# A change to a kernel

A Trainium2 kernel in Tile. Each change is traced through the code before it is run; then its result is given, and at the end why.

## The reference

~~~python
import numpy as np
def setup_inputs():
    n_experts, capacity, hidden, expert_hidden = 8, 256, 512, 2048
    return {
        "x": np.random.randn(n_experts, capacity, hidden).astype(np.float32),
        "w1": np.random.randn(n_experts, hidden, expert_hidden).astype(np.float32),
        "w2": np.random.randn(n_experts, expert_hidden, hidden).astype(np.float32),
        "b1": np.random.randn(n_experts, expert_hidden).astype(np.float32),
        "b2": np.random.randn(n_experts, hidden).astype(np.float32),
    }
def reference(x: np.ndarray, w1: np.ndarray, w2: np.ndarray,
              b1: np.ndarray, b2: np.ndarray) -> np.ndarray:
    h = np.matmul(x, w1) + b1[:, np.newaxis, :]
    h = np.maximum(h, 0)
    return (np.matmul(h, w2) + b2[:, np.newaxis, :]).astype(np.float32)
import numpy as _np_drawn
_drawn = setup_inputs
def setup_inputs():
    _np_drawn.random.seed(5911908)
    return _drawn()
~~~

## The kernel

This version passes the check below.

~~~python
from contextlib import ExitStack
import concourse.bass as bass
import concourse.tile as tile
from concourse import bass_utils, mybir
from concourse._compat import with_exitstack
@with_exitstack
def kernel_body(
    ctx: ExitStack,
    tc: tile.TileContext,
    x: bass.AP,
    w1: bass.AP,
    w2: bass.AP,
    b1: bass.AP,
    b2: bass.AP,
    out: bass.AP,
):
    nc = tc.nc
    fp32 = mybir.dt.float32
    fp16 = mybir.dt.float16
    relu = mybir.ActivationFunctionType.Relu
    PE = mybir.EngineType.PE
    E, T, H = x.shape
    M = w1.shape[2]
    P = 128
    nTB = T // P
    nKC = H // P
    nJ = M // P
    half = nJ // 2
    FIRST = 12
    B = 32
    nB = P // B
    LAG = 3
    NW = 3
    NPH = 4
    GROUPS = {0: 4, 4: 2}
    HALVED = (E - 2, E - 1)
    X_LOADS = {2: 2, 4: 4}
    group_of = {first + i: (first, n) for first, n in GROUPS.items() for i in range(n)}
    def sbuf(name, shape, dtype):
        return ctx.enter_context(nc.sbuf_tensor(name, shape, dtype))
    def sem(name):
        return ctx.enter_context(nc.semaphore(name=name))
    ones1 = sbuf("ones1", [1, P], fp16)
    warm = sbuf("warm", [1, P], fp16)
    b2_sb = sbuf("b2_sb", [1, (LAG + E) * H], fp16)
    b1_rows = sbuf("b1_rows", [E * nB, M // nB], fp32)
    b1T = sbuf("b1T", [P, nJ * B + nB - 1], fp32)
    w1_sb = sbuf("w1_sb", [P, NW * nKC * M], fp16)
    w2_sb = sbuf("w2_sb", [P, NW * nJ * H], fp16)
    xT = sbuf("xT", [P, 2 * nKC * T], fp16)
    hT = sbuf("hT", [P, (LAG + 1) * nJ * T], fp16)
    x32 = [sbuf(f"x32_{e}", [P, nTB, H], fp32) for e in range(2)]
    x16 = {}
    for e in range(2):
        x16[e] = (sbuf(f"x_{e}", [P, nTB, H], fp16), 0, nTB)
    x_group = {}
    for first, n in X_LOADS.items():
        R = n * T // P
        x_group[first] = sbuf(f"x_{first}", [P, R, H], fp16)
        for i in range(n):
            x16[first + i] = (x_group[first], i * (P // n), R)
    results = {}
    for first, n in GROUPS.items():
        t = sbuf(f"out_{first}", [P, n * nTB, H], fp32)
        for i in range(n):
            results[first + i] = t
    results[E - 2], results[E - 1] = x32
    ph = ctx.enter_context(nc.psum_tensor("ph", [P, NPH, H], fp32))
    po = ctx.enter_context(nc.psum_tensor("po", [P, 2 * nTB * H], fp32))
    landed = {}
    def load(engine, key, **kw):
        landed[key] = sem(f"d_{key}")
        engine.dma_start(**kw).then_inc(landed[key], 16)
    s_b1 = sem("b1T")
    s_xT = sem("xT")
    s_ph = sem("ph")
    s_credit = sem("ph_free")
    s_po = sem("po")
    s_out = [sem(f"out{tb}") for tb in range(nTB)]
    s_go = sem("weights")
    s_last = sem("last_stores")
    nc.vector.sem_inc(s_last, 16 * len(HALVED))
    def transposes(e):
        t, p0, R = x16[e]
        n = R // nTB
        if e >= 2:
            first = max(f for f in X_LOADS if f <= e)
            nc.vector.wait_ge(landed[f"x{first}"], 16)
            nc.vector.wait_ge(s_ph, nJ * (e - 1))
        mine = xT[:, e % 2 * nKC * T : (e % 2 + 1) * nKC * T].rearrange("p (kc t) -> p kc t", kc=nKC)
        last = None
        for g in range(T // R // B):
            src = t[p0 + B * g : p0 + B * (g + 1)]
            for b in range(nB):
                block = src[:, :, b * (H // nB) : (b + 1) * (H // nB)].rearrange(
                    "p (n tb) (i kc) -> p tb kc n i", tb=nTB, kc=nKC)
                dst = mine[b * B : (b + 1) * B].rearrange(
                    "p kc (tb g i n) -> p tb g kc n i", tb=nTB, i=B, n=n)
                if n == 1:
                    last = nc.vector.transpose(out=dst[:, :, g, :, 0, :], in_=block[:, :, :, 0, :])
                    continue
                for tb in range(nTB):
                    last = nc.vector.transpose(out=dst[:, tb, g], in_=block[:, tb])
        return last
    nc.vector.memset(ones1[:], 1.0)
    tc.keep_in_program_order(nc.scalar.activation(out=warm[:], in_=ones1[:], func=relu))
    tc.keep_in_program_order(nc.scalar.dma_start(
        out=b1_rows[:], in_=b1.rearrange("e (b i) -> (e b) i", b=nB)))
    for e in range(2):
        nc.sync.dma_start(out=x32[e][:], in_=x[e].rearrange("(p tb) h -> p tb h", tb=nTB))
    nc.vector.tensor_copy(out=x16[0][0][:], in_=x32[0][:])
    transposes(0)
    tc.keep_in_program_order(nc.scalar.copy(out=x16[1][0][:], in_=x32[1][:]))
    section = ctx.enter_context(ExitStack())
    by_hand = section.enter_context(tc.tile_critical(
        sync_engine=mybir.EngineType.SP, no_gpsimd_drain=True))
    def load_x(first):
        n = X_LOADS[first]
        R = n * T // P
        load(nc.gpsimd, f"x{first}", out=x_group[first][:],
             in_=x[first : first + n].rearrange("e (p r) h -> (e p) r h", r=R))
    def load_w1(e):
        if e >= NW:
            nc.gpsimd.wait_ge(s_ph, nJ * (e - NW + 1))
        at = e % NW * nKC * M
        load(nc.gpsimd, f"w1_{e}",
             out=w1_sb[:, at : at + nKC * M].rearrange("p (kc m) -> p kc m", kc=nKC),
             in_=w1[e].rearrange("(p kc) m -> p kc m", kc=nKC))
    def load_w2(e):
        if e >= NW:
            nc.gpsimd.wait_ge(s_po, nTB * (e - NW + 1))
        dst = w2_sb[:, e % NW * nJ * H : (e % NW + 1) * nJ * H].rearrange("p (j h) -> p j h", j=nJ)
        src = w2[e].rearrange("(p j) h -> p j h", j=nJ)
        cuts = (0, FIRST, nJ) if e in HALVED else (0, nJ)
        for lo, hi in zip(cuts, cuts[1:]):
            load(nc.gpsimd, f"w2_{e}_{lo}", out=dst[:, lo:hi], in_=src[:, lo:hi])
    def flush(first):
        n = GROUPS[first]
        for tb in range(nTB):
            nc.gpsimd.wait_ge(s_out[tb], first + n)
        load(nc.gpsimd, f"out{first}", in_=results[first][:],
             out=out[first : first + n].rearrange("e (p r) h -> (e p) r h", r=n * nTB))
    load_w1(0)
    load(nc.gpsimd, "b2", out=b2_sb[:, LAG * H :],
         in_=b2.rearrange("e h -> (e h)").rearrange("(o f) -> o f", o=1))
    for s in range(1, E + LAG - 1):
        if s < E:
            if s in X_LOADS:
                load_x(s)
            load_w1(s)
        if s >= LAG:
            load_w2(s - LAG)
    load_w2(E - 1)
    tc.wait_critical_data_deps()
    for first in GROUPS:
        flush(first)
    nc.vector.sem_inc(s_last, -16 * len(HALVED))
    nc.vector.sem_inc(s_xT, 1)
    for b in range(nB):
        turned = nc.vector.transpose(
            out=b1T[b * B : (b + 1) * B, nB - 1 - b : nB - 1 - b + nJ * B],
            in_=b1_rows[:].rearrange("r (i j) -> r j i", j=nJ),
        )
    turned.then_inc(s_b1, 1)
    def evict(e, tb):
        engine = nc.vector if tb else nc.scalar
        copy = nc.vector.tensor_copy if tb else nc.scalar.copy
        first, n = group_of.get(e, (e, 1))
        rows = P // n
        at = (e - first) * rows
        engine.wait_ge(s_po, nTB * e + tb + 1)
        for k in range(n):
            bank = (e % 2 * nTB + tb) * H
            last = copy(out=results[e][at : at + rows, k * nTB + tb, :],
                        in_=po[k * rows : (k + 1) * rows, bank : bank + H])
        last.then_inc(s_out[tb], 1)
    for s in range(E + LAG):
        if s + 1 < E:
            transposes(s + 1).then_inc(s_xT, 1)
        if s >= LAG:
            evict(s - LAG, 1)
    nc.scalar.wait_ge(s_b1, 1)
    for s in range(E + LAG):
        if s < E:
            split = group_of.get(s, (s, 1))[1]
            if s > LAG:
                nc.scalar.wait_ge(s_po, nTB * (s - LAG))
            for j in range(nJ):
                mine = hT[:, s % (LAG + 1) * nJ * T : (s % (LAG + 1) + 1) * nJ * T]
                bias_at = j * B + s * nB + nB - 1
                nc.scalar.wait_ge(s_ph, nJ * s + j + 1)
                nc.scalar.activation(
                    out=mine.rearrange("p (tb j k i) -> p j tb k i", tb=nTB, j=nJ, k=split)[:, j],
                    in_=ph[:, j % NPH, 0:T].rearrange("p (tb i k) -> p tb k i", tb=nTB, k=split),
                    func=relu,
                    bias=b1T[:, bias_at : bias_at + 1],
                    scale=1.0,
                ).then_inc(s_credit, 1)
        if s >= LAG:
            evict(s - LAG, 0)
    for first in GROUPS:
        nc.scalar.wait_ge(landed[f"out{first}"], 16)
    def go(key, n=1):
        nc.sync.wait_ge(landed[key], 16)
        nc.sync.sem_inc(s_go, n)
    def store(e, p0, p1, engine):
        dst = out[e].rearrange("(p r) h -> p r h", r=nTB)
        engine.dma_start(out=dst[p0:p1], in_=results[e][p0:p1]).then_inc(s_last, 16)
    for s in range(E + LAG):
        if s == 0:
            nc.sync.wait_ge(landed["b2"], 16)
        if s < E:
            nc.sync.wait_ge(s_xT, s + 1)
            go(f"w1_{s}")
        e = s - LAG
        if e >= 2:
            for tb in range(nTB):
                nc.sync.wait_ge(s_out[tb], e - 1)
        if e >= 0 and e not in HALVED:
            go(f"w2_{e}_0", 2 * nTB)
        elif e == E - 2:
            go(f"w2_{e}_0")
            go(f"w2_{e}_{FIRST}", 2 * nTB - 1)
        elif e == E - 1:
            go(f"w2_{e}_0")
            for tb in range(nTB):
                nc.sync.wait_ge(s_out[tb], e)
            store(E - 2, 0, P, nc.sync)
            go(f"w2_{e}_{FIRST}", 2 * nTB - 1)
    for tb in range(nTB):
        nc.sync.wait_ge(s_out[tb], E)
    store(E - 1, 0, P, nc.sync)
    nc.tensor.sem_inc(s_credit, NPH)
    def take(s, n=1):
        nc.tensor.wait_ge(s, n).then_inc(s, -n)
    def at(value, most):
        return nc.tensor.snap(value.with_bounds(min_val=0, max_val=most))
    with nc.Fori(0, E + LAG, 1, engines=[PE]) as s:
        nc.tensor.wait_ge(s_credit, NPH)
        w_at = at(s % NW * (nKC * M), (NW - 1) * nKC * M)
        with nc.tensor.If(s < E):
            x_at = at(s % 2 * (nKC * T), nKC * T)
            take(s_go)
            with nc.Fori(w_at, w_at + nJ, half, engines=[PE]) as w_from:
                w_from = w_from.with_bounds(min_val=0, max_val=(NW - 1) * nKC * M + half)
                for j in range(half):
                    for kc in range(nKC):
                        last = nc.tensor.matmul(
                            ph[:, j % NPH, 0:T],
                            w1_sb[:, bass.ds(w_from + (kc * M + j), P, nJ)],
                            xT[:, bass.ds(x_at + kc * T, T)],
                            start=(kc == 0),
                            stop=(kc == nKC - 1),
                        )
                        if kc == 0:
                            last.wait_op(s_credit, j + 1, "sem-ge")
                    last.then_inc(s_ph, 1)
                nc.tensor.sem_inc(s_credit, -half)
        with nc.tensor.If(s >= LAG):
            t_at = at((s + 1) % (LAG + 1) * (nTB * H), LAG * nTB * H)
            with nc.Fori(t_at, t_at + nTB * H, H, engines=[PE]) as t:
                t = t.with_bounds(min_val=0, max_val=((LAG + 1) * nTB - 1) * H)
                nc.tensor.wait_ge(s_go, 1)
                bank = po[:, bass.ds((t % (2 * nTB * H)).with_bounds(min_val=0, max_val=(2 * nTB - 1) * H), H)]
                nc.tensor.matmul(bank, ones1[:], b2_sb[:, bass.ds(s * H, H)],
                                 start=True, stop=False)
                for j in range(nJ):
                    if j == FIRST:
                        nc.tensor.wait_ge(s_go, 2)
                    last = nc.tensor.matmul(
                        bank,
                        hT[:, bass.ds(t * (nJ * P // H) + j * P, P)],
                        w2_sb[:, bass.ds(w_at + j * H, H)],
                        start=False,
                        stop=(j == nJ - 1),
                    )
                last.then_inc(s_po, 1)
                nc.tensor.sem_inc(s_go, -2)
    section.close()
    landing = nc.sync.nop().wait_op(s_last, 16 * len(HALVED), "sem-ge")
    tc.add_manual_dep(landing.ins, by_hand.name, mybir.DependencyInfo(
        mybir.DependencyClass.NoSync, mybir.DependencyReason.DATA), reason="behind the section")
_INS = ['x', 'w1', 'w2', 'b1', 'b2']
_OUTS = [((8, 256, 512), 'float32')]
def kernel(**inputs):
    import numpy as _np
    import concourse.bacc as _bacc
    import concourse.tile as _tile
    from concourse import mybir as _mybir
    from concourse.bass_utils import run_bass_kernel_spmd as _run
    nc = _bacc.Bacc("TRN2", target_bir_lowering=False, num_devices=1)
    arrays, args = {}, []
    for name in _INS:
        a = _np.ascontiguousarray(inputs[name])
        if a.dtype.kind in "iu":
            a = a.astype(_np.int64)
        arrays[f"in_{name}_dram"] = a
        args.append(nc.dram_tensor(f"in_{name}_dram", a.shape, _mybir.dt.from_np(a.dtype), kind="ExternalInput").ap())
    for i, (shape, dtype) in enumerate(_OUTS):
        dt = _mybir.dt.from_np(_np.dtype(dtype))
        args.append(nc.dram_tensor(f"out_{i}_dram", shape, dt, kind="ExternalOutput").ap())
    with _tile.TileContext(nc) as tc:
        kernel_body(tc, *args)
    r = _run(nc, [arrays], core_ids=[0])
    got = tuple(r.results[0][f"out_{i}_dram"] for i in range(len(_OUTS)))
    return got[0]
~~~

## The check

Each version is built for the chip and then run in the instruction-level simulator with its race detector on. The run must end, and the outputs must be finite and agree with the reference within bounds. A version can fail by a data race, a semaphore race, a deadlock, NaN or inf, wrong values, a read of memory that it has not written, or a refusal by the build. The simulator fills memory that was never written with NaN and refuses most reads of bytes that still belong to an earlier tile. Tile gives a tile its slot at its first write; tiles of one tag take their slots in the order in which the code first writes them, while other ready work may be reordered; a deadlock over slots is found when the kernel is built.

## Change 1, to the kernel above

~~~diff
--- before.py
+++ after.py
@@ -34,7 +34,7 @@
     NPH = 4
     GROUPS = {0: 4, 4: 2}
     HALVED = (E - 2, E - 1)
-    X_LOADS = {2: 2, 4: 4}
+    X_LOADS = {2: 4, 6: 2}
     group_of = {first + i: (first, n) for first, n in GROUPS.items() for i in range(n)}
     def sbuf(name, shape, dtype):
         return ctx.enter_context(nc.sbuf_tensor(name, shape, dtype))
@@ -43,8 +43,8 @@
     ones1 = sbuf("ones1", [1, P], fp16)
     warm = sbuf("warm", [1, P], fp16)
     b2_sb = sbuf("b2_sb", [1, (LAG + E) * H], fp16)
-    b1_rows = sbuf("b1_rows", [E * nB, M // nB], fp32)
-    b1T = sbuf("b1T", [P, nJ * B + nB - 1], fp32)
+    b1_rows = sbuf("b1_rows", [P, M // nB], fp32)
+    b1T = sbuf("b1T", [P, nJ * B], fp32)
     w1_sb = sbuf("w1_sb", [P, NW * nKC * M], fp16)
     w2_sb = sbuf("w2_sb", [P, NW * nJ * H], fp16)
     xT = sbuf("xT", [P, 2 * nKC * T], fp16)
@@ -80,6 +80,18 @@
     s_go = sem("weights")
     s_last = sem("last_stores")
     nc.vector.sem_inc(s_last, 16 * len(HALVED))
+    def rows_of(e):
+        return x16[e][2] // nTB, group_of.get(e, (e, 1))[1]
+    def by_row(e):
+        n, m = rows_of(e)
+        return n == 1 or m == 1 or n == m
+    def columns(e, ap):
+        n, m = rows_of(e)
+        if by_row(e) and n == m:
+            return ap.rearrange("p (k tb i) -> p tb k i", tb=nTB, k=m)
+        if by_row(e) and n > 1:
+            return ap.rearrange("p (n tb i) -> p tb i n", tb=nTB, n=n)
+        return ap.rearrange("p (tb i k) -> p tb k i", tb=nTB, k=m)
     def transposes(e):
         t, p0, R = x16[e]
         n = R // nTB
@@ -92,20 +104,23 @@
         for g in range(T // R // B):
             src = t[p0 + B * g : p0 + B * (g + 1)]
             for b in range(nB):
-                block = src[:, :, b * (H // nB) : (b + 1) * (H // nB)].rearrange(
-                    "p (n tb) (i kc) -> p tb kc n i", tb=nTB, kc=nKC)
-                dst = mine[b * B : (b + 1) * B].rearrange(
-                    "p kc (tb g i n) -> p tb g kc n i", tb=nTB, i=B, n=n)
-                if n == 1:
-                    last = nc.vector.transpose(out=dst[:, :, g, :, 0, :], in_=block[:, :, :, 0, :])
+                block = src[:, :, b * (H // nB) : (b + 1) * (H // nB)]
+                dst = mine[b * B : (b + 1) * B]
+                if by_row(e):
+                    last = nc.vector.transpose(
+                        out=dst.rearrange("p kc (r g i) -> p g kc r i", r=R, i=B)[:, g],
+                        in_=block.rearrange("p r (i kc) -> p kc r i", kc=nKC))
                     continue
                 for tb in range(nTB):
-                    last = nc.vector.transpose(out=dst[:, tb, g], in_=block[:, tb])
+                    last = nc.vector.transpose(
+                        out=dst.rearrange("p kc (tb g i n) -> p tb g kc n i", tb=nTB, i=B, n=n)[:, tb, g],
+                        in_=block.rearrange("p (n tb) (i kc) -> p tb kc n i", tb=nTB, kc=nKC)[:, tb])
         return last
     nc.vector.memset(ones1[:], 1.0)
     tc.keep_in_program_order(nc.scalar.activation(out=warm[:], in_=ones1[:], func=relu))
     tc.keep_in_program_order(nc.scalar.dma_start(
-        out=b1_rows[:], in_=b1.rearrange("e (b i) -> (e b) i", b=nB)))
+        out=b1_rows[:].rearrange("(b r) i -> b r i", b=nB)[:, 0:E],
+        in_=b1.rearrange("e (b i) -> b e i", b=nB)))
     for e in range(2):
         nc.sync.dma_start(out=x32[e][:], in_=x[e].rearrange("(p tb) h -> p tb h", tb=nTB))
     nc.vector.tensor_copy(out=x16[0][0][:], in_=x32[0][:])
@@ -156,12 +171,8 @@
         flush(first)
     nc.vector.sem_inc(s_last, -16 * len(HALVED))
     nc.vector.sem_inc(s_xT, 1)
-    for b in range(nB):
-        turned = nc.vector.transpose(
-            out=b1T[b * B : (b + 1) * B, nB - 1 - b : nB - 1 - b + nJ * B],
-            in_=b1_rows[:].rearrange("r (i j) -> r j i", j=nJ),
-        )
-    turned.then_inc(s_b1, 1)
+    nc.vector.transpose(
+        out=b1T[:], in_=b1_rows[:].rearrange("r (i j) -> r j i", j=nJ)).then_inc(s_b1, 1)
     def evict(e, tb):
         engine = nc.vector if tb else nc.scalar
         copy = nc.vector.tensor_copy if tb else nc.scalar.copy
@@ -182,16 +193,16 @@
     nc.scalar.wait_ge(s_b1, 1)
     for s in range(E + LAG):
         if s < E:
-            split = group_of.get(s, (s, 1))[1]
             if s > LAG:
                 nc.scalar.wait_ge(s_po, nTB * (s - LAG))
             for j in range(nJ):
                 mine = hT[:, s % (LAG + 1) * nJ * T : (s % (LAG + 1) + 1) * nJ * T]
-                bias_at = j * B + s * nB + nB - 1
+                bias_at = j * B + s
                 nc.scalar.wait_ge(s_ph, nJ * s + j + 1)
+                view = columns(s, ph[:, j % NPH, 0:T])
                 nc.scalar.activation(
-                    out=mine.rearrange("p (tb j k i) -> p j tb k i", tb=nTB, j=nJ, k=split)[:, j],
-                    in_=ph[:, j % NPH, 0:T].rearrange("p (tb i k) -> p tb k i", tb=nTB, k=split),
+                    out=mine.rearrange("p (tb j k i) -> p j tb k i", tb=nTB, j=nJ, k=view.shape[2])[:, j],
+                    in_=view,
                     func=relu,
                     bias=b1T[:, bias_at : bias_at + 1],
                     scale=1.0,
~~~

### Trace

1. The hunks in order.
   - `X_LOADS = {2: 4, 6: 2}`: x_group tiles, the `x{first}` semaphores, and the p0 and R of experts 2 to 7.
   - `b1_rows` goes from [32, 512] to [128, 512]; `b1T` goes from 515 to 512 columns.
   - New helpers `rows_of`, `by_row` and `columns`: views only.
   - `transposes`: column order in xT.
   - The b1 DMA: its destination is `"(b r) i -> b r i"` cut to `[:, 0:E]`.
   - One b1 transpose replaces four; s_b1 is kept.
   - Scalar activation: `bias_at = j * B + s`, and the ph and hT views.

2. Loads. R = 4*256/128 = 8 for x_2, with experts 2..5 at p0 = 0, 32, 64, 96. R = 4 for x_6, with experts 6 and 7 at p0 = 0 and 64. Tile sizes were R = 4 and 8 and are now 8 and 4, so the sum is unchanged. b1_rows has the same bytes per partition.

3. Could the later load deadlock? GpSimd meets `load_x(6)` at s = 6, after `load_w1(5)` with wait s_ph >= 48 and after `load_w2(2)`, which has no wait. Vector needs x6 in `transposes(6)`, issued in its trip s = 5, where it also waits s_ph >= 80. The value 48 comes from experts 0 to 2, whose inputs do not need x6. `max(f for f in X_LOADS if f <= e)` gives 2 for 2..5 and 6 for 6..7, and both keys exist when the vector code is emitted. No cycle is found, and each x buffer is written once.

4. Which path does each expert take? Rows (n, m): experts 0,1 are (1,4); 2,3 are (4,4); 4,5 are (4,2); 6,7 are (2,1). So `by_row` holds for all but 4 and 5.

5. Transposes. By row, the input is [32, kc 4, r R, i 32] and the output `"p kc (r g i) -> p g kc r i"` at g has the same shape.
   - Expert 0: column r*128 + 32g + i holds token 2(32g+i) + r.
   - Expert 2: g = 0 only, column 32r + i holds token 8i + r.
   - Expert 7: T//R = 64 partitions, g in 0..1, column 64r + 32g + i holds token 4(32g+i) + r.
   - Expert 4 keeps the old form: column 128tb + 4i + n, token 8i + 2n + tb.

   Hidden index 128b + 4i + kc lands on partition 32b + i, chunk kc, matching w1's `"(p kc) m"`. The operands have four dims including the partition.

6. Does the relu put tokens where `evict` expects them? Position (tb, k, i) must hold token 2m*i + 2k + tb.
   - Expert 0, default view: column 128tb + 4i + k is token 8i + 2k + tb, which matches.
   - Expert 2, `"(k tb i)"`: column 32(2k+tb) + i is token 8i + 2k + tb, which matches.
   - Expert 4, default with k = 2: token 4i + 2k + tb, which matches.
   - Expert 6, `"(n tb i) -> p tb i n"`: column 64(2n+tb) + i is token 4i + 2n + tb. `view.shape[2]` is 64, so the output is split as (k=64, i=2) and position 2i + n equals token//2, which matches m = 1.

   All shapes agree: [128, 2, 4, 32], [128, 2, 2, 64], [128, 2, 64, 2].

7. Bias arithmetic. If row 32b + e of b1_rows holds b1[e, 512b + ...], transposing 32x32 blocks puts element 16i + j at b1T[32b+i, 32j+e]. The unit is 16(32b+i) + j, matching w1's step nJ and w2's `"(p j) h"`. Column `j * B + s` reads e = s. The index is right: 0 for j = 0, s = 0; 487 for j = 15, s = 7, inside 512.

8. Who writes b1_rows? The only writer is `out=b1_rows[:].rearrange("(b r) i -> b r i", b=nB)[:, 0:E]`. With r = 32 and E = 8, under flat indexing it names partitions 0..7, 32..39, 64..71 and 96..103. No memset of b1_rows is printed. In the old code [32, 512] was filled by 8*4 rows.

9. Is the whole tile read? `in_=b1_rows[:].rearrange("r (i j) -> r j i", j=nJ)` takes all 128 partitions and 512 elements. Partitions 8..31, 40..63, 72..95 and 104..127 were never written: 96 rows of 512 fp32. This holds on every schedule, since no later writer exists.

10. Does the garbage reach an output? It lands in b1T columns 32j + 8..31, and the bias reads only 32j + 0..7. Thus the final values would be finite under flat addressing. The read itself nevertheless happens, and the check lists a read of memory that the kernel has not written as a failure.

11. Is the DMA destination itself sound? It steps 32 partitions in dim 0 and one partition in dim 1. The Trainium skill's DMA page states that an SBUF-side pattern whose non-leading dim steps whole partitions builds but mis-addresses: the partition comes from dim 0 only, and later steps run inside that partition's row. Then rows 1..7 of each quarter would go past the 2048-byte row into whatever lies behind. Rows 1..7 would then be unwritten as well, and the bias of experts 1..7 would be affected. Whether the simulator models this is not settled by the code; under either addressing the transpose meets unwritten bytes.

12. Order of the b1 path. The DMA is a Tile instruction before the section, and the old code read b1_rows at the same place behind the section's data dependencies. The single transpose increments s_b1 to 1, and scalar waits for 1 before its first bias. The previous four also signalled once, on the last. That chain closes.

13. Weighing. The layouts, loads and waits of the x and hT changes agree for every expert. The certain fault is the full-tile transpose of b1_rows, three quarters of which nothing writes, met early in vector's stream. The partition-stepping DMA is a second hazard before it. The forecast is a read of never-written memory; if the simulator reports it through the NaN fill, NaN on the way is the neighbouring outcome. A pass remains possible only if a transpose may carry unwritten bytes that nobody uses.

Verdict before the run: it reads memory that it has not written, or goes out of bounds (chance of passing: 23 in 100).

### Result

The version was refused by the build.

~~~text
AssertionError: Cannot rearrange SBTensorHandle or PSumTensorHandle across different partitions
  line 314, in kernel: kernel_body(tc, *args)
  line 122, in kernel_body: out=b1_rows[:].rearrange("(b r) i -> b r i", b=nB)[:, 0:E],
~~~

## Trying a fix

Step 11 found the place: line 122 splits the partitions of `b1_rows` with `"(b r) i -> b r i"`, and the rearrange is refused as going across different partitions. Four row-slice DMAs supply the same placement; a memset supplies the rows that step 9 found unwritten.

~~~diff
--- before.py
+++ after.py
@@ -119,7 +119,9 @@
     nc.vector.memset(ones1[:], 1.0)
     tc.keep_in_program_order(nc.scalar.activation(out=warm[:], in_=ones1[:], func=relu))
-    tc.keep_in_program_order(nc.scalar.dma_start(
-        out=b1_rows[:].rearrange("(b r) i -> b r i", b=nB)[:, 0:E],
-        in_=b1.rearrange("e (b i) -> b e i", b=nB)))
+    nc.vector.memset(b1_rows[:], 0.0)
+    for b in range(nB):
+        tc.keep_in_program_order(nc.scalar.dma_start(
+            out=b1_rows[b * B : b * B + E],
+            in_=b1[:, b * (M // nB) : (b + 1) * (M // nB)]))
     for e in range(2):
         nc.sync.dma_start(out=x32[e][:], in_=x[e].rearrange("(p tb) h -> p tb h", tb=nTB))
~~~

Each destination is now a plain slice of 8 partitions at 0, 32, 64 or 96, and all 128 rows are written before the single transpose. Tile orders the DMAs behind the memset and the section behind both. No tile grows. The remaining risks are the section's waits on four b1 DMAs instead of one and a refused view that the first message hid; the traced column arithmetic agrees for every expert. Chance of passing: 84 in 100.

The patched version passed the check.

The run confirms that the patched version builds and agrees with the reference; it was not run on a chip. The patch cures the fault and keeps the [P, 512] tile, the single transpose and `bias_at = j * B + s`. It gives up the single b1 DMA for four, each ordered behind a memset of the whole tile. No run tested the slices without the memset, so its need is not proven by a run.

## Why change 1 failed

The rule comes from the message: a rearrange of an SBTensorHandle or PSumTensorHandle may not go across different partitions, and here it is refused while the kernel is being traced, before any read of the tile. Before the change the on-chip side of this DMA was the plain `b1_rows[:]`, and `"e (b i) -> (e b) i"` did all the regrouping in DRAM. The other on-chip views keep dim 0 whole and regroup only free dims.

On a chip. The build refuses this version, so no program exists and nothing reaches a chip.

The trace in hindsight. Step 11 went wrong in its conclusion. It looked at the right line and cited the skill's warning about a non-leading dim that steps whole partitions, but took over that the pattern builds and asked only how the simulator would address it. It never asked whether the builder accepts the rearrange of `b1_rows[:]`. The code showed the special case: this was the only on-chip view that split dim 0. The skill's SBUF page says that partitions come from dim 0 alone; its DMA page says that such a pattern builds and runs, and the message shows that this rearrange call does not get that far.

Step 13 ranked the two hazards the wrong way round, since a refusal precedes any read. Steps 8 to 10 describe a second fault that holds by the printed code: at most 32 of 128 rows would be written and all 128 transposed. No run showed it alone, and the patched version does not have it, because its memset writes every row first. Steps 5 to 7, on the columns, the token order and the bias index, hold, and the patched version passed with those lines unchanged.

To carry over. When a change puts a rearrange on the SBUF side of a DMA, check first whether the pattern splits the partition dim; here, on an SBTensorHandle, the builder refuses that, and the regrouping can stand on the DRAM side of the DMA or be done by separate DMAs to plain partition slices.
